# A change to a kernel

A Trainium2 kernel in Tile for eight cores. Each change is traced through the code before it is run; then its result is given, and at the end why.

## The inputs

From the reference program:

~~~python
D_MODEL = 1024
BATCH = 1
SEQ = 512
DEPTH = 1
CHUNK = 64
Q_BLOCK = 128
SB_HEADS = 8
SB_HEAD_DIM = 64
SB_WIDTH = SB_HEADS * SB_HEAD_DIM
CA_HEADS = 8
CA_HEAD_DIM = 64
CA_WIDTH = CA_HEADS * CA_HEAD_DIM
CA_LEFT_CHUNKS = 8
CA_BAND = (CA_LEFT_CHUNKS + 1) * CHUNK
REL_CLIP = 256
N_BRANCH = 2
PROJ_WIDTH = 3 * SB_WIDTH + 3 * CA_WIDTH
N_EXPERTS = 32
TOP_K = 4
D_EXPERT = D_MODEL
SWIGLU_ALPHA = 1.702
SWIGLU_LIMIT = 7.0
MOE_BLOCK = 128
RMS_EPS = 1e-6
N_MOD = 6
kernel_name = 'hybrid_stickbreak_chunkattn_moe_block'
_drawn_inputs = setup_float32
def setup_float32(seed: int = 0) -> dict:
    key = jax.random.key(0)
    ks = jax.random.split(key, 24)
    L, D, E, I = DEPTH, D_MODEL, N_EXPERTS, D_EXPERT
    nrm = lambda k, shape, s: jax.random.normal(k, shape, jnp.float32) * s
    return {
        'x': nrm(ks[0], (BATCH, SEQ, D), 1.0),
        'c': nrm(ks[1], (BATCH, D), 1.0),
        'w_ada': nrm(ks[2], (L, D, N_MOD * D), 0.25 * D ** -0.5),
        'b_ada': nrm(ks[3], (L, N_MOD * D), 0.02),
        'g_pre_mix': 1.0 + nrm(ks[4], (L, D), 0.05),
        'g_post_mix': 1.0 + nrm(ks[5], (L, D), 0.05),
        'w_in': nrm(ks[6], (L, D, PROJ_WIDTH), D ** -0.5),
        'rel_bias': nrm(ks[7], (L, CA_HEADS, 2 * REL_CLIP + 1), 0.5),
        'w_branch_sb': nrm(ks[8], (L, SB_WIDTH, D), SB_WIDTH ** -0.5),
        'w_branch_ca': nrm(ks[9], (L, CA_WIDTH, D), CA_WIDTH ** -0.5),
        'w_gate': nrm(ks[10], (L, D, N_BRANCH * D), D ** -0.5),
        'b_gate': nrm(ks[11], (L, N_BRANCH * D), 0.02),
        'w_out': nrm(ks[12], (L, D, D), D ** -0.5),
        'g_pre_ffn': 1.0 + nrm(ks[13], (L, D), 0.05),
        'g_post_ffn': 1.0 + nrm(ks[14], (L, D), 0.05),
        'w_router': nrm(ks[15], (L, D, E), D ** -0.5),
        'b_router': nrm(ks[16], (L, E), 0.01),
        'w_e1': nrm(ks[17], (L, E, D, 2 * I), D ** -0.5),
        'b_e1': nrm(ks[18], (L, E, 2 * I), 0.02),
        'w_e2': nrm(ks[19], (L, E, I, D), I ** -0.5),
        'b_e2': nrm(ks[20], (L, E, D), 0.02),
    }
def setup_float32(seed=0):
    import zlib
    import numpy as np
    out = dict(_drawn_inputs(seed))
    spreads = {}
    factors = {'b_gate': 8.0, 'g_post_ffn': 5.048, 'b_router': 3.111, 'b_e1': 8.0, 'b_e2': 8.0}
    for name, (base, spread) in spreads.items():
        noise = np.random.default_rng([zlib.crc32(name.encode()), seed]).standard_normal(out[name].shape)
        drawn = base * np.exp(spread * noise) if base else spread * noise
        out[name] = __import__('jax').numpy.asarray(drawn.astype(out[name].dtype))
    for name, factor in factors.items():
        out[name] = (out[name] * factor).astype(out[name].dtype)
    return out
def setup_inputs():
    return {k: jnp.asarray(v).astype(jnp.bfloat16) for k, v in setup_float32(0).items()}
~~~

## The kernel

This version passes the check below.

~~~python
from concourse import mybir, bass
F16, BF, F32, I32 = mybir.dt.float16, mybir.dt.bfloat16, mybir.dt.float32, mybir.dt.int32
ACT = mybir.ActivationFunctionType
OP = mybir.AluOpType
AX = mybir.AxisListType
ET = mybir.EngineType
A8 = ("core_a", "core_b", "hbm")
G8 = [list(range(8))]
NEG = -1.0e30
EPS = 1e-6
ALPHA = 1.702
LIM = 7.0
C = 256
CAP = 191
PK = 384
NS = 34
def input_shard_spec():
    return {
        "w_ada": (None, None, A8),
        "w_branch_sb": (None, None, A8),
        "w_branch_ca": (None, None, A8),
        "rel_bias": (None, A8, None),
        "w_e1": (None, A8, None, None),
        "b_e1": (None, A8, None),
        "w_e2": (None, A8, None, None),
        "b_e2": (None, A8, None),
    }
def dep(tc, a, b, sync=False, reason="order"):
    cls = mybir.DependencyClass.Sync if sync else mybir.DependencyClass.NoSync
    tc.add_manual_dep(a.ins, b.ins.name, mybir.DependencyInfo(cls, mybir.DependencyReason.DATA), reason=reason)
def kernel(tc, ins, outs):
    nc = tc.nc
    out = outs[0]
    pid = nc.sync.partition_id()
    mult, add = OP.mult, OP.add
    with tc.sbuf_pool(name="const", bufs=1) as cp, tc.sbuf_pool(name="big", bufs=1) as bp, \
            tc.sbuf_pool(name="keep", bufs=1) as kp, tc.psum_pool(name="ps", bufs=8) as pp:
        def bank(dt=F32, n=512, nm="bk"):
            return pp.tile([128, n], dt, name=nm, tag="bk")
        def slot(i, shape, dt, nm):
            return bp.tile(shape, dt, name=nm, tag=f"o{i}_{nm}", offset=4096 * i)
        ep_cm = tc.sbuf_pool(name="early", bufs=1)
        ep = ep_cm.__enter__()
        rows = lambda ap: ap.rearrange("o (k p) -> (o k) p", p=128)
        cr = ep.tile([8, 128], BF, name="cr")
        nc.scalar.dma_start(out=cr[:], in_=rows(ins["c"]))
        wada = slot(30, [128, 8, 768], BF, "wada")
        wav = ins["w_ada"][0].rearrange("(k p) n -> p k n", p=128)
        for i in range(2):
            nc.sync.dma_start(out=wada[:, 4 * i:4 * i + 4, :], in_=wav[:, 4 * i:4 * i + 4, :])
        xt = slot(26, [128, 4, 1024], BF, "xt")
        xv = ins["x"][0].rearrange("(c p) d -> p c d", p=128)
        for c in range(2):
            nc.sync.dma_start(out=xt[:, 2 * c:2 * c + 2, :], in_=xv[:, 2 * c:2 * c + 2, :])
        win = slot(21, [128, 8, 6, 64], BF, "win")
        wv = ins["w_in"][0].rearrange("(k p) n -> p k n", p=128)
        for sl, part in enumerate([0, 3, 1, 4, 2, 5]):
            nc.sync.dma_start(out=win[:, :, sl, :], in_=wv[:, :, bass.ds(pid * 64 + 512 * part, 64)])
        vr = ep.tile([90, 128], BF, name="vr")
        nc.scalar.dma_start(out=vr[0:48, :], in_=rows(ins["b_ada"]))
        for i, nm in enumerate(["g_pre_mix", "g_post_mix", "g_pre_ffn", "g_post_ffn"]):
            nc.scalar.dma_start(out=vr[48 + 8 * i:56 + 8 * i, :], in_=rows(ins[nm]))
        for g in range(2):
            nc.sync.dma_start(out=vr[88 - 8 + g:89 - 8 + g, :], in_=ins["b_gate"][0:1, bass.ds(pid * 128 + 1024 * g, 128)])
        rbrow = ep.tile([1, 640], BF, name="rbrow")
        nc.scalar.dma_start(out=rbrow[:, 0:384], in_=ins["rel_bias"][0, :, 129:513])
        wg = slot(23, [128, 8, 2, 128], BF, "wg")
        wgv = ins["w_gate"][0].rearrange("(k p) n -> p k n", p=128)
        for g in range(2):
            nc.sync.dma_start(out=wg[:, :, g, :], in_=wgv[:, :, bass.ds(pid * 128 + 1024 * g, 128)])
        ve = ep.tile([96, 128], BF, name="ve")
        nc.sync.dma_start(out=ve[0:64, :], in_=ins["b_e1"][0].rearrange("e (k p) -> (e k) p", p=128))
        nc.sync.dma_start(out=ve[64:96, :], in_=ins["b_e2"][0].rearrange("e (k p) -> (e k) p", p=128))
        identf = cp.tile([128, 128], F32, name="identf")
        nc.gpsimd.memset(identf[:], 0.0)
        nc.gpsimd.affine_select(out=identf[:], in_=identf[:], compare_op=OP.not_equal, fill=1.0, base=0,
                                pattern=[[-1, 128]], channel_multiplier=1)
        identh = cp.tile([128, 128], F16, name="identh")
        identb = cp.tile([128, 128], BF, name="identb")
        nc.vector.tensor_copy(identb[:], identf[:])
        nc.vector.tensor_copy(identh[:], identf[:])
        mhalf = cp.tile([128, 4], F32, name="mhalf")
        nc.vector.memset(mhalf[:], -0.5)
        warm = cp.tile([128, 4], F32, name="warm")
        nc.scalar.activation(warm[:, 0:1], mhalf[:, 0:1], ACT.Softplus)
        ntri = cp.tile([128, 128], F16, name="ntri")
        nc.vector.memset(ntri[:], -1.0)
        nc.gpsimd.affine_select(out=ntri[:], in_=ntri[:], compare_op=OP.is_ge, fill=0.0, base=0,
                                pattern=[[-1, 128]], channel_multiplier=1)
        nones = cp.tile([128, 128], F16, name="nones")
        nc.vector.memset(nones[:], -1.0)
        cmask = cp.tile([128, 128], BF, name="cmask")
        nc.vector.memset(cmask[:], NEG)
        nc.gpsimd.affine_select(out=cmask[:], in_=cmask[:], compare_op=OP.is_ge, fill=0.0, base=0,
                                pattern=[[-1, 128]], channel_multiplier=1)
        flipb = cp.tile([128, 128], BF, name="flipb")
        nc.vector.memset(flipb[:], 0.0)
        nc.gpsimd.affine_select(out=flipb[:], in_=flipb[:], compare_op=OP.not_equal, fill=1.0, base=-127,
                                pattern=[[1, 128]], channel_multiplier=1)
        ones_h = cp.tile([128, 64], F16, name="ones_h")
        nc.vector.memset(ones_h[:], 1.0)
        modT = kp.tile([128, 48], F32, name="modT")
        xo = kp.tile([128, 512], BF, name="xo")
        x1 = kp.tile([128, 512], F32, name="x1")
        gfrow = kp.tile([128, 512], F16, name="gfrow")
        bcol = kp.tile([128, 96], F32, name="bcol")
        H = kp.tile([128, 4, 1024], BF, name="H")
        wsel = kp.tile([128, 4, 4], F32, name="wsel")
        gg = [kp.tile([128, 2, C], BF, name=f"gg{i}") for i in range(2)]
        sil = [kp.tile([128, 2, C], BF, name=f"sil{i}") for i in range(2)]
        uu = [kp.tile([128, 2, C], BF, name=f"uu{i}") for i in range(2)]
        Yg = kp.tile([128, 8, PK + C], BF, name="Yg")
        Y3 = kp.tile([128, 8, C], BF, name="Y3")
        ext = nc.dram_tensor("rbext", [1, 640], BF)
        ext = ext[:, :] if not isinstance(ext, bass.AP) else ext
        nc.vector.tensor_copy(rbrow[:, 384:640], rbrow[:, 383:384].to_broadcast([1, 256]))
        nc.gpsimd.dma_start(out=ext, in_=rbrow[:])
        tb = ep.tile([128, 512], BF, name="tb")
        e0 = ext[0:1, 0:640]
        toep = bass.AP(tensor=e0.tensor, offset=e0.offset, ap=[[1, 128], [1, 512]])
        nc.gpsimd.dma_start(out=tb[:], in_=toep)
        wb = ep.tile([128, 8, 128], BF, name="wb")
        nc.sync.dma_start(out=wb[0:64], in_=ins["w_branch_sb"][0].rearrange("(r d) n -> d r n", d=64))
        nc.sync.dma_start(out=wb[64:128], in_=ins["w_branch_ca"][0].rearrange("(r d) n -> d r n", d=64))
        for hh in range(2):
            nc.sync.dma_start(out=xo[64 * hh:64 * hh + 64, :],
                              in_=ins["x"][0, bass.ds(pid * 64, 64), 512 * hh:512 * hh + 512])
        wrt = ep.tile([128, 8, 32], BF, name="wrt")
        nc.sync.dma_start(out=wrt[:], in_=ins["w_router"][0].rearrange("(k p) n -> p k n", p=128))
        brt = ep.tile([64, 32], BF, name="brt")
        nc.sync.dma_start(out=brt[:], in_=ins["b_router"][0:1, :].to_broadcast([64, 32]))
        wout = slot(30, [128, 8, 1024], BF, "wout")
        last = None
        for q in range(4):
            last = nc.sync.dma_start(out=wout[:, 2 * q:2 * q + 2, :],
                                     in_=ins["w_out"][0].rearrange("(k p) n -> p k n", p=128)[:, 2 * q:2 * q + 2, :])
        chain = [last]
        np_ = [0]
        pv = bank(BF, 128)
        nc.tensor.transpose(pv[:, 0:8], cr[:, :], identb[0:8, 0:8])
        cT = ep.tile([128, 8], BF, name="cT")
        nc.vector.tensor_copy(cT[:], pv[:, 0:8])
        pm = bank()
        for j in range(6):
            for k in range(8):
                nc.tensor.matmul(pm[:, j:j + 1], lhsT=wada[:, k, 128 * j:128 * j + 128], rhs=cT[:, k:k + 1],
                                 start=(k == 0), stop=(k == 7))
        mmine = ep.tile([128, 6], F32, name="mmine")
        nc.vector.tensor_copy(mmine[:], pm[:, 0:6])
        mall8 = ep.tile([128, 8, 6], F32, name="mall8")
        with tc.collective(replica_groups=G8, shared_outs=[mall8[:]], sems=1) as cc:
            inc = cc.remote_dma_broadcast_einops(mall8[:], mmine[:], remote_sem=cc.sems[0], repeat="R p f -> S p R f")
            cc.wait_inc(cc.sems[0], inc, acquire=[mall8[:]])
        pv = bank(BF, 128)
        nc.tensor.transpose(pv[:, 0:82], vr[0:82, :], identb[0:82, 0:82])
        vcol = ep.tile([128, 82], F32, name="vcol")
        nc.vector.tensor_copy(vcol[:], pv[:, 0:82])
        ss = ep.tile([128, 4], F32, name="ss")
        rs = ep.tile([128, 4], F32, name="rs")
        junk = ep.tile([128, 1024], BF, name="junk")
        dg = ep.tile([128, 4, 128], F16, name="dg")
        for g in range(2):
            s = slice(2 * g, 2 * g + 2)
            for c in (2 * g, 2 * g + 1):
                nc.scalar.activation(junk[:], xt[:, c, :], ACT.Square, accum_out=ss[:, c:c + 1])
            nc.vector.tensor_scalar(ss[:, s], ss[:, s], 1.0 / 1024, EPS, op0=mult, op1=add)
            nc.gpsimd.tensor_tensor(rs[:, s], ss[:, s], mhalf[:, s], op=OP.pow)
            for c in (2 * g, 2 * g + 1):
                nc.vector.tensor_scalar(dg[:, c, :], identh[:], rs[:, c:c + 1], None, op0=mult)
        hT = slot(24, [128, 8, 512], F16, "hT")
        xnT = slot(28, [128, 8, 512], F16, "xnT")
        for k in range(8):
            px = bank()
            for c in range(4):
                nc.tensor.matmul(px[:, 128 * c:128 * c + 128], lhsT=xt[:, c, 128 * k:128 * k + 128], rhs=dg[:, c, :],
                                 start=True, stop=True)
            if k % 2:
                nc.vector.tensor_copy(xnT[:, k, :], px[:])
            else:
                nc.scalar.copy(xnT[:, k, :], px[:])
        gcol = ep.tile([128, 8], F32, name="gcol")
        nc.vector.tensor_add(modT[:], mall8[:].rearrange("p r f -> p (r f)"), vcol[:, 0:48])
        nc.vector.scalar_tensor_tensor(gcol[:], modT[:, 8:16], 1.0, vcol[:, 48:56], op0=add, op1=mult)
        for k in range(8):
            if k % 3 == 2:
                nc.scalar.activation(hT[:, k, :], xnT[:, k, :], ACT.Identity, bias=modT[:, k:k + 1], scale=gcol[:, k:k + 1])
            else:
                nc.vector.tensor_scalar(hT[:, k, :], xnT[:, k, :], gcol[:, k:k + 1], modT[:, k:k + 1], op0=mult, op1=add)
        pq, pk, pvv = bank(), bank(), bank()
        for k in range(8):
            nc.tensor.matmul(pq[:], lhsT=win[:, k, 0:2, :], rhs=hT[:, k, :], start=(k == 0), stop=(k == 7))
            nc.tensor.matmul(pk[:], lhsT=win[:, k, 2:4, :], rhs=hT[:, k, :], start=(k == 0), stop=(k == 7))
        qT = ep.tile([128, 512], F16, name="qT")
        kT = ep.tile([128, 512], F16, name="kT")
        nc.scalar.mul(qT[:], pq[:], 0.125)
        nc.vector.tensor_copy(kT[:], pk[:])
        nc.vector.memset(tb[0:64, 0:64], NEG)
        z = [bank(nm="z") for _ in range(4)]
        sp = slot(26, [128, 4, 512], F16, "sp")
        aT = slot(27, [128, 4, 512], F16, "aT")
        pr = slot(28, [128, 4, 512], F16, "pr")
        pT = slot(29, [128, 4, 512], F16, "pT")
        lastsp = None
        for J in (3, 2, 1, 0):
            s = slice(128 * J, 512)
            nc.tensor.matmul(z[J][:, s], lhsT=kT[0:64, 128 * J:128 * J + 128], rhs=qT[0:64, s], start=True, stop=False)
            nc.tensor.matmul(z[J][:, 128 * J:128 * J + 128], lhsT=identb[:], rhs=cmask[:], start=False, stop=True)
            lastsp = nc.scalar.activation(sp[:, J, s], z[J][:, s], ACT.Softplus)
        nmx = ep.tile([128, 4], F32, name="nmx")
        sm = ep.tile([128, 4], F32, name="sm")
        ds_ = ep.tile([128, 4, 128], F16, name="ds_")
        zcs = [None] * 4
        for I in (3, 2, 1, 0):
            n = 128 * (I + 1)
            zc = zcs[I] = bank(nm="zc")
            nc.tensor.matmul(zc[:, 0:n], lhsT=qT[64:128, 128 * I:128 * I + 128], rhs=kT[64:128, 0:n], start=True, stop=False)
            for J in range(I + 1):
                nc.tensor.matmul(zc[:, 128 * J:128 * J + 128], lhsT=tb[:, 128 * (I - J):128 * (I - J) + 128],
                                 rhs=flipb[:], start=False, stop=(J == I))
            nc.vector.tensor_reduce(nmx[:, I:I + 1], zc[:, 0:n], axis=AX.X, op=OP.max, negate=True)
        for J in (3, 2, 1, 0):
            for K in range(J, 4):
                t = slice(128 * K, 512)
                nc.tensor.matmul(z[J][:, t], lhsT=(ntri if K == J else nones)[:], rhs=sp[:, K, t], start=False,
                                 stop=(K == 3), skip_group_check=True)
        for I in (3, 2, 1, 0):
            n = 128 * (I + 1)
            ex = nc.scalar.activation(pr[:, I, 0:n], zcs[I][:, 0:n], ACT.Exp, bias=nmx[:, I:I + 1], accum_out=sm[:, I:I + 1])
            dep(tc, ex, lastsp)
            nc.vector.reciprocal(sm[:, I:I + 1], sm[:, I:I + 1])
            nc.vector.tensor_scalar(ds_[:, I, :], identh[:], sm[:, I:I + 1], None, op0=mult)
        for J in (3, 2, 1, 0):
            s = slice(128 * J, 512)
            ex = nc.scalar.activation(aT[:, J, s], z[J][:, s], ACT.Exp)
            dep(tc, ex, lastsp)
        for c in range(4):
            for k in range(8):
                nc.tensor.matmul(pvv[:, 128 * c:128 * c + 128], lhsT=hT[:, k, 128 * c:128 * c + 128],
                                 rhs=win[:, k, 4:6, :], start=(k == 0), stop=(k == 7))
        v = ep.tile([128, 4, 128], F16, name="v")
        nc.vector.tensor_copy(v[:].rearrange("p c d -> p (c d)"), pvv[:])
        for J in range(4):
            pt = bank(nm="pt")
            for I in range(J, 4):
                nc.tensor.matmul(pt[:, 128 * I:128 * I + 128], lhsT=pr[:, I, 128 * J:128 * J + 128], rhs=ds_[:, I, :],
                                 start=True, stop=True)
            nc.vector.tensor_copy(pT[:, J, 128 * J:512], pt[:, 128 * J:512])
        oT = ep.tile([128, 512], F16, name="oT")
        po = bank(nm="po")
        for J in range(4):
            s = slice(128 * J, 512)
            nc.tensor.matmul(po[0:64, s], lhsT=v[:, J, 0:64], rhs=aT[:, J, s], start=(J == 0), stop=(J == 3))
        po2 = bank(nm="po2")
        for J in range(4):
            s = slice(128 * J, 512)
            nc.tensor.matmul(po2[64:128, s], lhsT=v[:, J, 64:128], rhs=pT[:, J, s], start=(J == 0), stop=(J == 3))
        nc.vector.tensor_copy(oT[0:64, :], po[0:64, :])
        nc.vector.tensor_copy(oT[64:128, :], po2[64:128, :])
        oall = slot(24, [128, 8, 512], F16, "oall")
        gt = ep.tile([128, 2, 512], F16, name="gt")
        hb = ep.tile([128, 2], F32, name="hb")
        nc.vector.tensor_scalar(hb[:], vcol[:, 80:82], 0.5, None, op0=mult)
        for g in range(2):
            pg = bank(nm="pg")
            for k in range(8):
                nc.tensor.matmul(pg[:], lhsT=wg[:, k, g, :], rhs=hT[:, k, :], start=(k == 0), stop=(k == 7))
            th = ep.tile([128, 512], F16, name="th", tag="th")
            i_ = nc.scalar.activation(th[:], pg[:], ACT.Tanh, scale=0.5, bias=hb[:, g:g + 1])
            dep(tc, i_, lastsp)
            nc.vector.tensor_scalar(gt[:, g, :], th[:], 0.5, 0.5, op0=mult, op1=add)
        with tc.collective(replica_groups=G8, shared_outs=[oall[:]], sems=1) as cc:
            inc = cc.remote_dma_broadcast_einops(oall[:], oT[:], remote_sem=cc.sems[0], repeat="R p f -> S p R f")
            cc.wait_inc(cc.sems[0], inc, acquire=[oall[:]])
        def piece(src):
            j = np_[0]
            np_[0] += 1
            t = slot(j % NS, [128, 8, 256], BF, f"w{j}")
            d = nc.sync.dma_start(out=t[:], in_=src)
            if len(chain) >= 2:
                dep(tc, d, chain[-2], sync=True, reason="pace")
            chain.append(d)
            return t
        W1, W2 = [], []
        for e in range(4):
            v1 = ins["w_e1"][0, e].rearrange("(k p) n -> p k n", p=128)
            v2 = ins["w_e2"][0, e].rearrange("(k p) n -> p k n", p=128)
            W1.append([[piece(v1[:, :, 1024 * g + 256 * q:1024 * g + 256 * q + 256]) for g in range(2)] for q in range(4)])
            W2.append([piece(v2[:, :, 256 * q:256 * q + 256]) for q in range(4)])
        ones_b = cp.tile([128, 128], BF, name="ones_b")
        nc.gpsimd.memset(ones_b[:], 1.0)
        utri = cp.tile([128, 128], BF, name="utri")
        nc.gpsimd.memset(utri[:], 1.0)
        nc.gpsimd.affine_select(out=utri[:], in_=utri[:], compare_op=OP.is_gt, fill=0.0, base=0,
                                pattern=[[1, 128]], channel_multiplier=-1)
        pairm = cp.tile([128, 128], F32, name="pairm")
        nc.gpsimd.tensor_add(pairm[:, 0:64], identf[:, 0:64], identf[:, 64:128])
        nc.gpsimd.tensor_copy(pairm[:, 64:128], pairm[:, 0:64])
        selm = cp.tile([128, 4, 64], BF, name="selm")
        nc.gpsimd.memset(selm[:], 0.0)
        for R in range(8):
            nc.gpsimd.tensor_add(selm[:, 0, 0:16], selm[:, 0, 0:16], identb[:, 16 * R:16 * R + 16])
        for c in range(1, 4):
            nc.gpsimd.tensor_copy(selm[:, c, 16 * c:16 * c + 16], selm[:, 0, 0:16])
        iot = ep.tile([128, PK], I32, name="iot")
        nc.gpsimd.iota(iot[:], pattern=[[1, PK]], base=0, channel_multiplier=0)
        ioth = cp.tile([128, PK], F16, name="ioth")
        nc.gpsimd.tensor_copy(ioth[:], iot[:])
        for t in gg + uu + sil + [Yg, Y3]:
            nc.gpsimd.memset(t[:], 0.0)
        pv2 = bank(BF, 128)
        nc.tensor.transpose(pv2[:, 0:96], ve[:, :], identb[0:96, 0:96])
        nc.vector.tensor_copy(bcol[:], pv2[:, 0:96])
        nc.vector.tensor_scalar(bcol[:, 64:96], bcol[:, 64:96], ALPHA, None, op0=mult)
        vv = ep.tile([128, 4, 8], F32, name="vv")
        nc.vector.tensor_mul(vv[:, 0, :], modT[:, 16:24], vcol[:, 56:64])
        nc.vector.scalar_tensor_tensor(vv[:, 1, :], modT[:, 32:40], 1.0, vcol[:, 64:72], op0=add, op1=mult)
        nc.vector.tensor_copy(vv[:, 2, :], modT[:, 24:32])
        nc.vector.tensor_mul(vv[:, 3, :], modT[:, 40:48], vcol[:, 72:80])
        vrow = ep.tile([128, 3, 512], F16, name="vrow")
        for i in range(4):
            dv = ep.tile([128, 8, 128], F16, name="dv", tag="dv")
            for k in range(8):
                nc.gpsimd.tensor_scalar(dv[:, k, :], identh[:], vv[:, i, k:k + 1], None, op0=mult)
            pw = bank(nm="pw")
            for k in range(8):
                nc.tensor.matmul(pw[64 * (k // 4):64 * (k // 4) + 64, 128 * (k % 4):128 * (k % 4) + 128], lhsT=ones_h[:],
                                 rhs=dv[:, k, :], start=True, stop=True)
            nc.scalar.copy(vrow[:, i, :] if i < 3 else gfrow[:], pw[:])
        py = [bank(nm="py"), bank(nm="py")]
        for g in range(2):
            s = slice(64 * g, 64 * g + 64)
            for R in range(8):
                nc.tensor.matmul(py[g][:], lhsT=wb[s, R, :], rhs=oall[s, R, :], start=(R == 0), stop=(R == 7))
        m1 = ep.tile([128, 2, 512], F16, name="m1")
        mT = ep.tile([128, 512], F16, name="mT")
        for g in range(2):
            nc.vector.tensor_mul(m1[:, g, :], py[g][:], gt[:, g, :])
        nc.vector.tensor_add(mT[:], m1[:, 0, :], m1[:, 1, :])
        mall = ep.tile([128, 8, 64], F16, name="mall")
        with tc.collective(replica_groups=G8, shared_outs=[mall[:]], sems=1) as cc:
            inc = cc.remote_dma_broadcast_einops(mall[:], mT[:].rearrange("p (s t) -> p s t", s=8), remote_sem=cc.sems[0],
                                                 rearrange="R p S t -> S p R t")
            cc.wait_inc(cc.sems[0], inc, acquire=[mall[:]])
        px = bank(nm="pmix")
        for R in range(8):
            for hh in range(2):
                nc.tensor.matmul(px[64 * hh:64 * hh + 64, :], lhsT=mall[:, R, :], rhs=wout[:, R, 512 * hh:512 * hh + 512],
                                 start=(R == 0), stop=(R == 7))
        def rstd(src, nm):
            s1 = ep.tile([128, 1], F32, name=nm + "a")
            nc.scalar.activation(junk[:, 0:512], src, ACT.Square, accum_out=s1[:])
            ps = bank(nm="prs")
            nc.tensor.matmul(ps[:, 0:1], lhsT=pairm[:], rhs=s1[:], start=True, stop=True)
            s2 = ep.tile([128, 1], F32, name=nm + "b")
            nc.vector.tensor_scalar(s2[:], ps[:, 0:1], 1.0 / 1024, EPS, op0=mult, op1=add)
            s3 = ep.tile([128, 1], F32, name=nm + "c")
            nc.gpsimd.tensor_tensor(s3[:], s2[:], mhalf[:, 0:1], op=OP.pow)
            return s3
        r1 = rstd(px[:], "r1")
        t1 = ep.tile([128, 512], F32, name="t1", tag="t1")
        nc.vector.scalar_tensor_tensor(t1[:], px[:], r1[:], vrow[:, 0, :], op0=mult, op1=mult)
        nc.vector.tensor_add(x1[:], t1[:], xo[:])
        r2 = rstd(x1[:], "r2")
        t2 = ep.tile([128, 512], F32, name="t2", tag="t1")
        nc.vector.scalar_tensor_tensor(t2[:], x1[:], r2[:], vrow[:, 1, :], op0=mult, op1=mult)
        h2h = ep.tile([128, 512], F16, name="h2h")
        nc.vector.tensor_add(h2h[:], t2[:], vrow[:, 2, :])
        h2b = ep.tile([128, 512], BF, name="h2b")
        nc.vector.tensor_copy(h2b[:], h2h[:])
        ph = bank(F16, nm="ph")
        for c in range(4):
            nc.tensor.transpose(ph[:, 128 * c:128 * c + 128], h2h[:, 128 * c:128 * c + 128], identh[:])
        h2T = ep.tile([128, 4, 128], F16, name="h2T")
        nc.scalar.copy(h2T[:].rearrange("p a b -> p (a b)"), ph[:])
        pl = bank(nm="pl")
        for k in range(8):
            nc.tensor.matmul(pl[0:64, 0:32], lhsT=h2T[:, k % 4, 64 * (k // 4):64 * (k // 4) + 64], rhs=wrt[:, k, :],
                             start=(k == 0), stop=(k == 7))
        lg = ep.tile([64, 32], F32, name="lg")
        nc.vector.tensor_add(lg[:], pl[0:64, 0:32], brt[:])
        t8 = ep.tile([64, 8], F32, name="t8")
        nc.vector.max(t8[:], lg[:])
        nm = ep.tile([64, 1], F32, name="nm")
        nc.vector.tensor_scalar(nm[:], t8[:, 0:1], -1.0, None, op0=mult)
        el = ep.tile([64, 32], F32, name="el")
        nc.scalar.activation(el[:], lg[:], ACT.Exp, bias=nm[:])
        nc.scalar.activation(warm[0:64, 1:2], el[:, 0:1], ACT.Silu)
        wsum = ep.tile([64, 1], F32, name="wsum")
        wm = ep.tile([64, 32], F32, name="wm")
        nc.vector.scalar_tensor_tensor(wm[:], lg[:], t8[:, 3:4], el[:], op0=OP.is_ge, op1=mult, accum_out=wsum[:])
        nc.vector.reciprocal(wsum[:], wsum[:])
        wn = ep.tile([64, 32], F32, name="wn")
        nc.vector.tensor_scalar(wn[:], wm[:], wsum[:], None, op0=mult)
        with tc.collective(replica_groups=G8, shared_outs=[H[:], wsel[:]], sems=2) as cc:
            tot = 0
            for hh in range(2):
                tot += cc.remote_dma_broadcast_einops(H[:, :, 512 * hh:512 * hh + 512], h2b[64 * hh:64 * hh + 64, :],
                                                      remote_sem=cc.sems[0], repeat="R (c t) f -> S (R t) c f", sizes={"c": 4})
            inc = cc.remote_dma_broadcast_einops(wsel[:], wn[:], remote_sem=cc.sems[1],
                                                 rearrange="R (c t) (S e) -> S (R t) c e", sizes={"c": 4})
            cc.wait_inc(cc.sems[0], tot, acquire=[H[:]])
            cc.wait_inc(cc.sems[1], inc, acquire=[wsel[:]])
        ep_cm.__exit__(None, None, None)
        with tc.sbuf_pool(name="moe", bufs=1, reuse_waits="tile") as mp:
            msk = mp.tile([128, 4, 4], BF, name="msk")
            nc.vector.tensor_scalar(msk[:], wsel[:], 0.0, None, op0=OP.is_gt)
            pc = bank(nm="pc")
            f = msk[:].rearrange("p c e -> p (c e)")
            nc.tensor.matmul(pc[:, 0:16], lhsT=utri[:], rhs=f, start=True, stop=False)
            for c in range(1, 4):
                nc.tensor.matmul(pc[:, 4 * c:16], lhsT=ones_b[:], rhs=f[:, 0:16 - 4 * c], start=False, stop=(c == 3))
            pn = bank(nm="pn")
            for c in range(4):
                nc.tensor.matmul(pn[:, 0:4], lhsT=ones_b[:], rhs=f[:, 4 * c:4 * c + 4], start=(c == 0), stop=(c == 3))
            nf = mp.tile([128, 4], F32, name="nf")
            bs = mp.tile([128, 4], F32, name="bs")
            nc.vector.tensor_scalar(nf[:, 0:2], pn[:, 0:2], 1.0, float(CAP), op0=OP.max, op1=OP.min)
            nc.vector.tensor_scalar(nf[:, 2:4], pn[:, 2:4], 1.0, float(C), op0=OP.max, op1=OP.min)
            nc.vector.memset(bs[:, 0:1], 0.0)
            nc.vector.tensor_copy(bs[:, 1:2], nf[:, 0:1])
            nc.vector.tensor_add(bs[:, 2:3], nf[:, 0:1], nf[:, 1:2])
            room = mp.tile([128, 1], F32, name="room")
            nc.vector.tensor_scalar(room[:], bs[:, 2:3], -1.0, float(PK), op0=mult, op1=add)
            nc.vector.tensor_tensor(nf[:, 2:3], nf[:, 2:3], room[:], op=OP.min)
            cnt = mp.tile([128, 8], I32, name="cnt")
            nc.vector.tensor_copy(cnt[:, 0:4], nf[:])
            nc.vector.tensor_copy(cnt[:, 4:7], bs[:, 0:3])
            why = "clamped to this range on the device"
            engs = (ET.PE, ET.Activation, ET.DVE)
            ns = [nc.values_load(cnt[0:1, e:e + 1], engines=engs, min_val=1, max_val=C, skip_runtime_bounds_check_because=why)
                  for e in range(4)]
            bases = [0] + [nc.values_load(cnt[0:1, 4 + e:5 + e], engines=(ET.DVE,), min_val=0, max_val=PK - 1,
                                          skip_runtime_bounds_check_because=why) for e in (1, 2)]
            posm = mp.tile([128, 4, 4], F32, name="posm")
            fp = posm[:].rearrange("p c e -> p (c e)")
            nc.vector.scalar_tensor_tensor(fp, pc[:, 0:16], 1.0, f, op0=add, op1=mult)
            nc.vector.tensor_scalar(fp, fp, -1.0, None, op0=add)
            posg = mp.tile([128, 4, 3], F32, name="posg")
            okf = mp.tile([128, 4, 4], F32, name="okf")
            nc.vector.tensor_tensor(okf[:], posm[:], nf[:].unsqueeze(1).to_broadcast([128, 4, 4]), op=OP.is_lt)
            nc.vector.tensor_mul(okf[:], okf[:], msk[:])
            nc.vector.tensor_tensor(posg[:], posm[:, :, 0:3], bs[:, 0:3].unsqueeze(1).to_broadcast([128, 4, 3]), op=add)
            nc.vector.scalar_tensor_tensor(posg[:], posg[:], 1.0, okf[:, :, 0:3], op0=add, op1=mult)
            nc.vector.tensor_scalar(posg[:], posg[:], -1.0, None, op0=add)
            wa = mp.tile([128, 4, 4], F32, name="wa")
            nc.vector.tensor_scalar(wa[:], wsel[:], 1.0 / ALPHA, None, op0=mult)
            Ps = [mp.tile([128, 4, C], BF, name=f"P{i}") for i in range(2)]
            P3w = mp.tile([128, 4, C], BF, name="P3w")
            PwT = mp.tile([128, 3, 512], BF, name="PwT")
            PwT3 = mp.tile([128, 2, 512], BF, name="PwT3")
            HI = mp.tile([128, 8, C], BF, name="hid")
            xs = [mp.tile([128, 8, C], BF, name=f"xs{i}") for i in range(2)]
            for e in range(4):
                n = ns[e]
                ptr, dtr, atr = nc.tensor.shape_register(e), nc.vector.shape_register(e), nc.scalar.shape_register(e)
                nc.tensor.move_shape([ptr], [[(1, n)]])
                nc.vector.move_shape([dtr], [[(1, n)]])
                nc.scalar.move_shape([atr], [[(1, n)]])
                d2 = nc.vector.shape_register(4 + e)
                nc.vector.move_shape([d2], [[(1, n), (C, 2)]])
                X, P = xs[e % 2], Ps[e % 2]
                for c in range(4):
                    nc.vector.tensor_scalar(P[:, c, :], ioth[:, 0:C], posm[:, c, e:e + 1], None, op0=OP.is_equal)
                for kk in range(4):
                    pd = bank(nm="pd")
                    for k2 in range(2):
                        k = 2 * kk + k2
                        for c in range(4):
                            nc.tensor.matmul(pd[:, C * k2:C * k2 + C].shape_from_register(ptr), lhsT=H[:, c, 128 * k:128 * k + 128],
                                             rhs=P[:, c, :].shape_from_register(ptr), start=(c == 0), stop=(c == 3))
                    nc.vector.tensor_copy(X[:, 2 * kk:2 * kk + 2, :].shape_from_register(d2),
                                          pd[:].rearrange("p (a b) -> p a b", a=2).shape_from_register(d2))
                for q in range(4):
                    G, S, U = gg[q % 2], sil[q % 2], uu[q % 2]
                    for i2 in range(2):
                        i = 2 * q + i2
                        ph = bank(nm="phid")
                        for g in range(2):
                            for k in range(8):
                                nc.tensor.matmul(ph[:, C * g:C * g + C].shape_from_register(ptr),
                                                 lhsT=W1[e][q][g][:, k, 128 * i2:128 * i2 + 128],
                                                 rhs=X[:, k, :].shape_from_register(ptr), start=(k == 0), stop=(k == 7))
                        nc.vector.tensor_scalar(G[:, i2, :].shape_from_register(dtr), ph[:, 0:C].shape_from_register(dtr),
                                                bcol[:, 16 * e + i:16 * e + i + 1], LIM, op0=add, op1=OP.min)
                        nc.scalar.activation(S[:, i2, :].shape_from_register(atr), G[:, i2, :].shape_from_register(atr),
                                             ACT.Silu, scale=ALPHA)
                        nc.vector.tensor_scalar(U[:, i2, :].shape_from_register(dtr), ph[:, C:2 * C].shape_from_register(dtr),
                                                bcol[:, 16 * e + 8 + i:16 * e + 9 + i], LIM, op0=add, op1=OP.min)
                    nc.vector.tensor_scalar(U[:].shape_from_register(d2), U[:].shape_from_register(d2), -LIM, 1.0,
                                            op0=OP.max, op1=add)
                    nc.vector.tensor_mul(HI[:, 2 * q:2 * q + 2, :], S[:], U[:])
                if e == 3:
                    for c in range(4):
                        nc.vector.tensor_scalar(P3w[:, c, :], ioth[:, 0:C], posm[:, c, 3:4], wa[:, c, 3:4], op0=OP.is_equal, op1=mult)
                    for j in range(2):
                        pw = bank(nm="pw3")
                        for c in range(4):
                            nc.tensor.matmul(pw[:, 128 * c:128 * c + 128], lhsT=P3w[:, c, 128 * j:128 * j + 128], rhs=identb[:],
                                             start=True, stop=True)
                        nc.scalar.copy(PwT3[:, j, :], pw[:])
                    ye3 = slot(25, [128, 2, 1024], BF, "ye3")
                    parts = [slot(21 + i, [128, 4, 512], BF, f"part{i}") for i in range(2)]
                    palls = [slot(23 + i, [128, 4, 512], BF, f"pall{i}") for i in range(2)]
                    pff = bank(nm="pff")
                    s1 = mp.tile([128, 1], F32, name="s1")
                    jk = mp.tile([128, 512], BF, name="jk")
                for q in range(4):
                    py = bank(nm="py2")
                    for k2 in range(2):
                        for k in range(8):
                            nc.tensor.matmul(py[:, C * k2:C * k2 + C].shape_from_register(ptr),
                                             lhsT=W2[e][q][:, k, 128 * k2:128 * k2 + 128],
                                             rhs=HI[:, k, :].shape_from_register(ptr), start=(k == 0), stop=(k == 7))
                    for k2 in range(2):
                        k = 2 * q + k2
                        nc.scalar.activation(Y3[:, k, :].shape_from_register(atr), py[:, C * k2:C * k2 + C].shape_from_register(atr),
                                             ACT.Identity, bias=bcol[:, 64 + 8 * e + k:65 + 8 * e + k])
                    if e == 3 and q % 2:
                        hh = q // 2
                        pt = bank(BF, 1024, nm="ptr3")
                        for j in range(2):
                            for k4 in range(4):
                                nc.tensor.transpose(pt[:, 512 * j + 128 * k4:512 * j + 128 * k4 + 128],
                                                    Y3[:, 4 * hh + k4, 128 * j:128 * j + 128], identb[:])
                        nc.scalar.copy(ye3[:, 0, 512 * hh:512 * hh + 512], pt[:, 0:512])
                        nc.vector.tensor_copy(ye3[:, 1, 512 * hh:512 * hh + 512], pt[:, 512:1024])
                        part, pall = parts[hh], palls[hh]
                        for c in range(4):
                            pf = bank(nm="pf3")
                            for j in range(2):
                                nc.tensor.matmul(pf[:], lhsT=PwT3[:, j, 128 * c:128 * c + 128], rhs=ye3[:, j, 512 * hh:512 * hh + 512],
                                                 start=(j == 0), stop=(j == 1 and c % 2 == 0))
                            if c % 2:
                                nc.tensor.matmul(pf[:], lhsT=identb[:], rhs=pre[:, c, 512 * hh:512 * hh + 512], start=False, stop=True)
                                nc.scalar.copy(part[:, c, :], pf[:])
                            else:
                                nc.vector.tensor_add(part[:, c, :], pf[:], pre[:, c, 512 * hh:512 * hh + 512])
                        with tc.collective(replica_groups=G8, shared_outs=[pall[:]], sems=1) as cc:
                            inc = cc.remote_dma_broadcast_einops(pall[:], part[:], remote_sem=cc.sems[0],
                                                                 rearrange="R (S t) c f -> S (R t) c f")
                            cc.wait_inc(cc.sems[0], inc, acquire=[pall[:]])
                        h = slice(64 * hh, 64 * hh + 64)
                        for c in range(4):
                            nc.tensor.matmul(pff[h, :], lhsT=selm[:, c, :], rhs=pall[:, c, :], start=(c == 0), stop=(c == 3))
                        nc.scalar.activation(jk[h, :], pff[h, :], ACT.Square, accum_out=s1[h, :])
                if e < 3:
                    nc.vector.tensor_copy(Yg[:, :, bass.ds(bases[e], C)] if e else Yg[:, :, 0:C], Y3[:])
                if e == 2:
                    Pg = [slot(14 + i, [128, 4, PK], BF, f"Pg{i}") for i in range(3)]
                    for i in range(3):
                        for c in range(4):
                            nc.vector.tensor_scalar(Pg[i][:, c, :], ioth[:], posg[:, c, i:i + 1], wa[:, c, i:i + 1],
                                                    op0=OP.is_equal, op1=mult)
                    for j in range(3):
                        pw = bank(nm="pw2")
                        for c in range(4):
                            for i in range(3):
                                nc.tensor.matmul(pw[:, 128 * c:128 * c + 128], lhsT=Pg[i][:, c, 128 * j:128 * j + 128], rhs=identb[:],
                                                 start=(i == 0), stop=(i == 2))
                        nc.scalar.copy(PwT[:, j, :], pw[:])
                    ye = slot(17, [128, 3, 1024], BF, "ye")
                    for j in range(3):
                        pt = bank(BF, 1024, nm="ptr")
                        for k in range(8):
                            nc.tensor.transpose(pt[:, 128 * k:128 * k + 128], Yg[:, k, 128 * j:128 * j + 128], identb[:])
                        nc.scalar.copy(ye[:, j, 0:512], pt[:, 0:512])
                        nc.vector.tensor_copy(ye[:, j, 512:1024], pt[:, 512:1024])
                    pre = slot(19, [128, 4, 1024], BF, "pre")
                    for hh in range(2):
                        for c in range(4):
                            pf = bank(nm="pf")
                            for j in range(3):
                                nc.tensor.matmul(pf[:], lhsT=PwT[:, j, 128 * c:128 * c + 128], rhs=ye[:, j, 512 * hh:512 * hh + 512],
                                                 start=(j == 0), stop=(j == 2))
                            if c % 2:
                                nc.vector.tensor_copy(pre[:, c, 512 * hh:512 * hh + 512], pf[:])
                            else:
                                nc.scalar.copy(pre[:, c, 512 * hh:512 * hh + 512], pf[:])
            prs = bank(nm="prs2")
            nc.tensor.matmul(prs[:, 0:1], lhsT=pairm[:], rhs=s1[:], start=True, stop=True)
            s2 = mp.tile([128, 1], F32, name="s2")
            nc.vector.tensor_scalar(s2[:], prs[:, 0:1], 1.0 / 1024, EPS, op0=mult, op1=add)
            s3 = mp.tile([128, 1], F32, name="s3")
            nc.gpsimd.tensor_tensor(s3[:], s2[:], mhalf[:, 0:1], op=OP.pow)
            t3 = mp.tile([128, 512], F32, name="t3")
            nc.vector.scalar_tensor_tensor(t3[:], pff[:], s3[:], gfrow[:], op0=mult, op1=mult)
            ob = mp.tile([128, 512], BF, name="ob")
            nc.vector.tensor_add(ob[:], t3[:], x1[:])
            oa = slot(26, [128, 8, 512], BF, "oa")
            with tc.collective(replica_groups=G8, shared_outs=[oa[:]], sems=1) as cc:
                inc = cc.remote_dma_broadcast_einops(oa[:], ob[:], remote_sem=cc.sems[0], repeat="R p f -> S p R f")
                cc.wait_inc(cc.sems[0], inc, acquire=[oa[:]])
            ov = out[0].rearrange("(r t) (h f) -> h t r f", t=64, h=2)
            for hh in range(2):
                (nc.sync if hh else nc.scalar).dma_start(out=ov[hh], in_=oa[64 * hh:64 * hh + 64])
~~~

## The check

Each version is built for the chip and then run in the instruction-level simulator with its race detector on. The run must end, and the outputs must be finite and agree with the reference within bounds. A version can fail by a data race, a semaphore race, a deadlock, NaN or inf, wrong values, a read of memory that it has not written, or a refusal by the build. The simulator fills memory that was never written with NaN and refuses most reads of bytes that still belong to an earlier tile. Tile gives a tile its slot at its first write; tiles of one tag take their slots in the order in which the code first writes them, while other ready work may be reordered; a deadlock over slots is found when the kernel is built.

## Change 1, to the kernel above

~~~diff
--- before.py
+++ after.py
@@ -43,7 +43,7 @@
         ep = ep_cm.__enter__()
         rows = lambda ap: ap.rearrange("o (k p) -> (o k) p", p=128)
         cr = ep.tile([8, 128], BF, name="cr")
-        nc.scalar.dma_start(out=cr[:], in_=rows(ins["c"]))
+        nc.sync.dma_start(out=cr[:], in_=rows(ins["c"]))
         wada = slot(30, [128, 8, 768], BF, "wada")
         wav = ins["w_ada"][0].rearrange("(k p) n -> p k n", p=128)
         for i in range(2):
@@ -111,14 +111,6 @@
         uu = [kp.tile([128, 2, C], BF, name=f"uu{i}") for i in range(2)]
         Yg = kp.tile([128, 8, PK + C], BF, name="Yg")
         Y3 = kp.tile([128, 8, C], BF, name="Y3")
-        ext = nc.dram_tensor("rbext", [1, 640], BF)
-        ext = ext[:, :] if not isinstance(ext, bass.AP) else ext
-        nc.vector.tensor_copy(rbrow[:, 384:640], rbrow[:, 383:384].to_broadcast([1, 256]))
-        nc.gpsimd.dma_start(out=ext, in_=rbrow[:])
-        tb = ep.tile([128, 512], BF, name="tb")
-        e0 = ext[0:1, 0:640]
-        toep = bass.AP(tensor=e0.tensor, offset=e0.offset, ap=[[1, 128], [1, 512]])
-        nc.gpsimd.dma_start(out=tb[:], in_=toep)
         wb = ep.tile([128, 8, 128], BF, name="wb")
         nc.sync.dma_start(out=wb[0:64], in_=ins["w_branch_sb"][0].rearrange("(r d) n -> d r n", d=64))
         nc.sync.dma_start(out=wb[64:128], in_=ins["w_branch_ca"][0].rearrange("(r d) n -> d r n", d=64))
@@ -159,10 +151,14 @@
         rs = ep.tile([128, 4], F32, name="rs")
         junk = ep.tile([128, 1024], BF, name="junk")
         dg = ep.tile([128, 4, 128], F16, name="dg")
+        junk2 = slot(33, [128, 1024], BF, "junk2")
         for g in range(2):
             s = slice(2 * g, 2 * g + 2)
             for c in (2 * g, 2 * g + 1):
-                nc.scalar.activation(junk[:], xt[:, c, :], ACT.Square, accum_out=ss[:, c:c + 1])
+                if c % 2:
+                    nc.vector.scalar_tensor_tensor(junk2[:], xt[:, c, :], 1.0, xt[:, c, :], op0=mult, op1=mult, accum_out=ss[:, c:c + 1])
+                else:
+                    nc.scalar.activation(junk[:], xt[:, c, :], ACT.Square, accum_out=ss[:, c:c + 1])
             nc.vector.tensor_scalar(ss[:, s], ss[:, s], 1.0 / 1024, EPS, op0=mult, op1=add)
             nc.gpsimd.tensor_tensor(rs[:, s], ss[:, s], mhalf[:, s], op=OP.pow)
             for c in (2 * g, 2 * g + 1):
@@ -186,6 +182,14 @@
                 nc.scalar.activation(hT[:, k, :], xnT[:, k, :], ACT.Identity, bias=modT[:, k:k + 1], scale=gcol[:, k:k + 1])
             else:
                 nc.vector.tensor_scalar(hT[:, k, :], xnT[:, k, :], gcol[:, k:k + 1], modT[:, k:k + 1], op0=mult, op1=add)
+        ext = nc.dram_tensor("rbext", [1, 640], BF)
+        ext = ext[:, :] if not isinstance(ext, bass.AP) else ext
+        nc.vector.tensor_copy(rbrow[:, 384:640], rbrow[:, 383:384].to_broadcast([1, 256]))
+        nc.gpsimd.dma_start(out=ext, in_=rbrow[:])
+        tb = ep.tile([128, 512], BF, name="tb")
+        e0 = ext[0:1, 0:640]
+        toep = bass.AP(tensor=e0.tensor, offset=e0.offset, ap=[[1, 128], [1, 512]])
+        nc.gpsimd.dma_start(out=tb[:], in_=toep)
         pq, pk, pvv = bank(), bank(), bank()
         for k in range(8):
             nc.tensor.matmul(pq[:], lhsT=win[:, k, 0:2, :], rhs=hT[:, k, :], start=(k == 0), stop=(k == 7))
@@ -305,8 +309,6 @@
         nc.gpsimd.iota(iot[:], pattern=[[1, PK]], base=0, channel_multiplier=0)
         ioth = cp.tile([128, PK], F16, name="ioth")
         nc.gpsimd.tensor_copy(ioth[:], iot[:])
-        for t in gg + uu + sil + [Yg, Y3]:
-            nc.gpsimd.memset(t[:], 0.0)
         pv2 = bank(BF, 128)
         nc.tensor.transpose(pv2[:, 0:96], ve[:, :], identb[0:96, 0:96])
         nc.vector.tensor_copy(bcol[:], pv2[:, 0:96])
@@ -319,13 +321,15 @@
         vrow = ep.tile([128, 3, 512], F16, name="vrow")
         for i in range(4):
             dv = ep.tile([128, 8, 128], F16, name="dv", tag="dv")
-            for k in range(8):
-                nc.gpsimd.tensor_scalar(dv[:, k, :], identh[:], vv[:, i, k:k + 1], None, op0=mult)
+            nc.vector.tensor_mul(dv[:], identh[:].unsqueeze(1).to_broadcast([128, 8, 128]),
+                                 vv[:, i, :].unsqueeze(2).to_broadcast([128, 8, 128]))
             pw = bank(nm="pw")
             for k in range(8):
                 nc.tensor.matmul(pw[64 * (k // 4):64 * (k // 4) + 64, 128 * (k % 4):128 * (k % 4) + 128], lhsT=ones_h[:],
                                  rhs=dv[:, k, :], start=True, stop=True)
             nc.scalar.copy(vrow[:, i, :] if i < 3 else gfrow[:], pw[:])
+        for t in gg + uu + sil + [Yg, Y3]:
+            nc.vector.memset(t[:], 0.0)
         py = [bank(nm="py"), bank(nm="py")]
         for g in range(2):
             s = slice(64 * g, 64 * g + 64)
~~~

### Trace

1. Hunks in order.
 - `cr` load moves from the scalar queue to the sync queue; same tile, same bytes.
 - The `rbext` block (`ext`, the `rbrow` extension, two gpsimd DMAs, `tb`) leaves its early place.
 - `junk2 = slot(33, [128, 1024], BF, "junk2")` is new: 2048 bytes at 4096*33, tag `o33_junk2`. Odd `c` now squares on the vector engine into it, accumulating into `ss[:, c:c + 1]`.
 - The `rbext` block reappears after the `hT` loop.
 - The gpsimd memsets of `gg`, `uu`, `sil`, `Yg`, `Y3` go; `dv` becomes one vector multiply with two broadcast inputs.
 - Those memsets reappear on the vector engine after the `vrow` loop.

2. `cr` on sync. Its reader is `nc.tensor.transpose(pv[:, 0:8], cr[:, :], ...)`, and Tile supplies that dependency. It is now the first DMA on the sync queue, ahead of `wada`. Closed.

3. `junk2` bytes against the other slots. It covers 135168 to 137215.
 - `wada` is 8*768*2 = 12288 bytes at 122880, ending at 135168: slots 30 to 32, so no overlap.
 - `xt` is 8192 bytes at slot 26, `hT` slots 24-25, `xnT` 28-29: no overlap.
 - `wout` is 8*1024*2 = 16384 bytes at 122880, ending at 139264: slots 30 to 33. `junk2` falls on `wout[:, 6, :]`.
 - Piece `w33` also takes slot 33, but it can only come after `wout` is released, later than the mixing matmuls.

4. Question: does `junk2` destroy `wout`, or lock against it? In code the four `wout` DMAs precede the squares, and `wout` is read much later at `rhs=wout[:, R, 512 * hh:512 * hh + 512]`. A slot is given at the first write and both tiles are tracked, so silent overwriting is not the outcome; the question is which one obtains slot 33 first.
 - If `wout` is first, `junk2` waits for `wout`'s release, after `px`. `px` needs `mall`, hence `oall`, `hT`, `dg`, `rs`, `ss[:, 1:2]`, which is the accumulator output of the waiting instruction. That closes a cycle, which the build would find.
 - If `junk2` is first, `wout` waits for the `c = 3` square, which needs only `xt`. No cycle.

5. Which comes first? `wout` cannot take its range at once: `wada` holds 30-32 until the last `pm` matmul has read it, although those matmuls stand later in the code. So the code order of first writes does not settle the matter. The tags differ, and ready work may be reordered.
 - `wout`'s prerequisites: the `cr` transpose, the `cT` copy, both `wada` DMAs (128*4*768*2 = 786432 bytes each), then 48 matmuls. With `j` outside and `k` inside, already `j = 0` needs `wada[:, 4..7]`, from the second DMA; only its first four can precede it. Each matmul has its own 128-column weights. The Trainium skill's TensorE page gives about 107 ns for a weight load and a floor near 25 ns per small matmul, so the train is a few microseconds after the second `wada` DMA.
 - The first `junk2` write: `xt[:, 1, :]`, from the first `xt` DMA, 128*2*1024*2 = 524288 bytes, queued directly behind `wada`. At the DMA page's HBM limit of about 358 GB/s that is about 1.5 microseconds of data. It does not need `cT`, `pm`, `mmine`, `mall8` or `vcol`.
 - On sync, `wout` also stands behind six `win` loads, two gate bias rows, two `wg`, two `ve`, two `wb`, two `xo`, `wrt` and `brt`.
 The square thus becomes ready before `wada` is free by a margin of microseconds, on these estimates. The vector engine's ready work earlier in the code is small constants; the large `Yg` memset stands later in the code, but ready work may be reordered.

6. Second trip: `c = 3` uses the same `junk2` and waits for the second `xt` DMA. The slot remains held by `junk2`, so `wout` starts after it. Then the `pace` chain: `chain = [last]` holds the last `wout` DMA, and the piece at `j = 1` waits on it through `chain[-2]`. That DMA waits only for the squares and `wada`, so no cycle. The precise scheduling policy is not printed, so the order in step 5 stays a likelihood.

7. The square instruction itself: `(xt * 1.0) * xt`, BF inputs, one SBUF BF output, F32 accumulator. Both inputs start at partition 0, so the vector page's different-quadrant hang does not arise. The `wsum` use of the same instruction form with `op1=mult` is divided into the weights as a sum, so the accumulator adds. The vector engine computes in fp32, so `ss` agrees closely with the scalar version. Columns 0 and 2 come from the scalar engine, 1 and 3 from vector; `nc.vector.tensor_scalar(ss[:, s], ...)` reads both after tracked writes.

8. Moved `rbext` block. `rbrow[:, 0:384]` is loaded earlier; the copy fills 384:640 before `dma_start(out=ext, in_=rbrow[:])`. The Toeplitz read reaches 127 + 511 = 638, inside 640. Does anything read `tb` before it? `nc.vector.memset(tb[0:64, 0:64], NEG)` and the `lhsT=tb[...]` matmuls both follow the new position. The DMA page says a later DMA on one queue is not ordered behind an earlier one's writes, so the DRAM read needs a completion wait. The write and read of `ext` are the unchanged adjacent pair through one tensor, for Tile's dependency tracking; moving both together removes no edge.

9. `dv`. `identh[:].unsqueeze(1)` gives [128,1,128] broadcast over 8; `vv[:, i, :].unsqueeze(2)` gives [128,8,1] broadcast over 128. Element (p,k,m) is identh[p,m]*vv[p,i,k], the same diagonal as `dv[:, k, :]` before. Inputs are F16 and F32, output F16, all in SBUF from partition 0. Tag `dv` has one buffer: trip `i = 1` waits for the eight matmuls of `i = 0`, and nothing in those waits for `i = 1`. Trip 3 writes `gfrow`. Closed.

10. Moved memsets. Targets are SBUF tiles in `kp`, zeroed whole. First later writers are the expert loops (`G`, `S`, `U`, `Y3`, `Yg`), all after the new place in code. Full reads such as `nc.vector.tensor_mul(HI[...], S[:], U[:])` still find zeros in the unwritten columns. `Yg` is 8*640 = 5120 elements per partition, costing time only. No read falls between the old and new positions.

11. Weighing: values, operands and initialisation hold. The riskiest access is `junk2` on slot 33, beneath `wout`. A slot deadlock at build is the one serious alternative. It closes because `wada`, still needed by `lhsT=wada[:, k, ...]`, keeps `wout` out while the square needs only `xt`. Forecast: a pass, with that deadlock as the main remaining chance.

Verdict before the run: it passes the check (chance of passing: 71 in 100).

### Result

The version deadlocked.

~~~text
concourse.bass_interp.DeadlockException: Deadlock detected!
Tile junk2_268 (needed by I-270, InstTensorScalarPtr from kernel.py::159) is waiting for a slot of tag 'o33_junk2' of pool 'big' (bufs=1); live tiles on the bytes of that tag's free slots: wout_194.
Tile dv_681 (needed by I-682, InstTensorTensor from kernel.py::324) is waiting for a slot of tag 'dv' (without tag= or offset=, a tile's tag is its name) of pool 'early' (bufs=1); all of that tag's slots are held by dv_669.
Tile w21_580 (needed by I-581, InstDMACopy from kernel.py::282) is waiting for a slot of tag 'o21_w21' of pool 'big' (bufs=1); live tiles on the bytes of that tag's free slots: win_119.
Tile w22_582 (needed by I-583, InstDMACopy from kernel.py::282) is waiting for a slot of tag 'o22_w22' of pool 'big' (bufs=1); live tiles on the bytes of that tag's free slots: win_119.
If the tiles on a line above must be live at the same time, raise bufs= for their tag or give some of them another tag.
If tiles on the same bytes must be live at the same time, give one of them other bytes, for example with offset= or a larger ring window.
Core 0, ins I-271, InstTensorScalarPtr from kernel.py::162 deadlocked waiting for instruction I-270, InstTensorScalarPtr from kernel.py::159 to complete in instruction I-271
Core 0, ins I-272, InstTensorTensor from kernel.py::163 deadlocked waiting for instruction I-271, InstTensorScalarPtr from kernel.py::162 to complete in instruction I-272
Core 0, ins I-272, InstTensorTensor from kernel.py::163 deadlocked waiting for instruction I-270, InstTensorScalarPtr from kernel.py::159 to complete in instruction I-272
Core 0, ins I-273, InstTensorScalarPtr from kernel.py::165 deadlocked waiting for instruction I-272, InstTensorTensor from kernel.py::163 to complete in instruction I-273
Core 0, ins I-274, InstTensorScalarPtr from kernel.py::165 deadlocked waiting for instruction I-272, InstTensorTensor from kernel.py::163 to complete in instruction I-274
[cut]
~~~

## Trying a fix

Step 4, first bullet, found this cycle: junk2_268's first write I-270 waits on wout_194 at slot 33, and I-271 and I-272 wait behind it. Overlapping placed tiles take first writes in code order, refuting step 5. junk2 needs bytes whose first earlier owner is none: slot 24, before hT.

~~~diff
--- before.py
+++ after.py
@@ -152,5 +152,5 @@
         junk = ep.tile([128, 1024], BF, name="junk")
         dg = ep.tile([128, 4, 128], F16, name="dg")
-        junk2 = slot(33, [128, 1024], BF, "junk2")
+        junk2 = slot(24, [128, 1024], BF, "junk2")
         for g in range(2):
             s = slice(2 * g, 2 * g + 2)
~~~

junk2 now covers bytes 98304 to 100351. wg ends at 98304 and xt starts at 106496, so no earlier tile is underneath. hT is the next owner, and its values already depend on both vector squares through ss, rs, dg and xnT, so its wait adds no cycle. The pool's extent is unchanged. The dv, w21 and w22 lines should go with the cycle. The remaining risk is a hidden fault in the moved rbext block or the vector work. Chance of passing: 88 in 100.

The patched version passed the check.

The pass confirms that slot 24 removes the cycle, and the `dv`, `w21` and `w22` waits, which had only stood behind it, now end. The patch cures the fault and gives up nothing of the change; `hT` gains no new dependency, since it already needs both vector squares. Slot 25, also under `hT`, would have served. The run did not test each moved hunk alone, and the patched version was not run on a chip.

## Why change 1 failed

Of placed tiles that overlap, Tile keeps the first writes in program order, each waiting for the last use of the tiles written earlier on its bytes. This is a rule of the tool's ordering, not a limit of the chip. Before the change all the squares wrote `junk`, a tile in `ep` with its own bytes, so none of them depended on the release of `wout`.

On a chip. The build stops while the instructions are being ordered, so no program exists and nothing reaches a chip.

The trace in hindsight. Steps 3 and 4 had the overlap and the cycle right. Step 5 lost it with "So the code order of first writes does not settle the matter. The tags differ, and ready work may be reordered." Different tags do not free placed tiles that share bytes: code order settles which is written first. Transfer times and matmul costs were then used on a question that they cannot decide.

Step 6 repeated the assumption with "The slot remains held by `junk2`". Step 11 then closed the risk because `wada` "keeps `wout` out". That delays the first write of `wout` but does not put `junk2` ahead of it. The printed code had `wout` first and its release dependent on the squares, which was enough to forecast the deadlock.

To carry over. When a scratch tile is put on bytes that overlap a tile whose first write stands earlier in the code, check whether that tile's release depends on the scratch's own instruction. If it does, the build deadlocks, whatever the timing estimates say. Put the scratch on bytes where no earlier tile's last use depends on the scratch's own instruction. A later owner of those bytes then waits for the scratch, and that wait adds nothing if the owner already depends on the scratch's work.
